# A change to a kernel

A Trainium2 kernel in raw Bass for eight cores. Each change is traced through the code before it is run; then its result is given, and at the end why.

## The inputs

From the reference program:

~~~python
D_MODEL = 1024
BATCH = 1
SEQ = 512
DEPTH = 1
DEC_BATCH = 8
DEC_SEQ = 1
PAST_LEN = 512
PAGE_SIZE = 128
HEAD_DIM = 64
HEADS_PER_GROUP = 4
DIL_GROUPS = ((128, 1), (512, 4), (2048, 16))
N_ATT_GROUPS = len(DIL_GROUPS)
ATT_WIDTH = N_ATT_GROUPS * HEADS_PER_GROUP * HEAD_DIM
ATT_OUT = HEADS_PER_GROUP * HEAD_DIM
QBLOCK = 128
POOL_WINDOWS = (2, 4, 8, 16)
N_POOL_GROUPS = len(POOL_WINDOWS)
POOL_WIDTH = D_MODEL // 2
POOL_GROUP = POOL_WIDTH // N_POOL_GROUPS
POOL_BUF = max(POOL_WINDOWS) - 1
SSM_WIDTH = D_MODEL // 2
SSM_GROUP_CH = 16
SSM_GROUPS = SSM_WIDTH // SSM_GROUP_CH
SSM_STATE = 64
N_BRANCH = 3
IN_COLS = 3 * ATT_WIDTH + POOL_WIDTH + SSM_WIDTH + N_BRANCH * D_MODEL
SPLIT_POINTS = (ATT_WIDTH, 2 * ATT_WIDTH, 3 * ATT_WIDTH,
                3 * ATT_WIDTH + POOL_WIDTH, 3 * ATT_WIDTH + POOL_WIDTH + SSM_WIDTH)
D_FF = ((8 * D_MODEL + 3 * 256 - 1) // (3 * 256)) * 256
ALPHA = (2 * DEPTH) ** 0.25
BETA = (8 * DEPTH) ** -0.25
LN_EPS = 1e-5
~~~

The reference program's inputs, by name, type and shape, before any split over the cores:

~~~text
x_prompt: float32 [1, 512, 1024]
x_sample: float32 [8, 1, 1024]
cache_k_w128: float32 [1, 8, 128, 4, 64]
cache_v_w128: float32 [1, 8, 128, 4, 64]
cache_k_w512: float32 [1, 8, 512, 4, 64]
cache_v_w512: float32 [1, 8, 512, 4, 64]
cache_k_w2048: float32 [1, 8, 512, 4, 64]
cache_v_w2048: float32 [1, 8, 512, 4, 64]
state_pool: float32 [1, 8, 15, 512]
state_ssm_re: float32 [1, 8, 32, 64]
state_ssm_im: float32 [1, 8, 32, 64]
w_in: float32 [1, 1024, 6400]
pool_w: float32 [1, 4, 128, 128]
pool_scale: float32 [1, 512]
ssm_lambda_re: float32 [1, 32, 64]
ssm_lambda_im: float32 [1, 32, 64]
ssm_b_re: float32 [1, 32, 64, 16]
ssm_b_im: float32 [1, 32, 64, 16]
ssm_c_re: float32 [1, 32, 16, 64]
ssm_c_im: float32 [1, 32, 16, 64]
ssm_d: float32 [1, 512]
ssm_log_step: float32 [1, 32]
ssm_w_glu: float32 [1, 512, 512]
w_br_att: float32 [1, 256, 1024]
w_br_pool: float32 [1, 512, 1024]
w_br_ssm: float32 [1, 512, 1024]
w_out: float32 [1, 1024, 1024]
ln1_g: float32 [1, 1024]
ln1_b: float32 [1, 1024]
ffn_w_gate: float32 [1, 1024, 2816]
ffn_w_up: float32 [1, 1024, 2816]
ffn_w_down: float32 [1, 2816, 1024]
ln2_g: float32 [1, 1024]
ln2_b: float32 [1, 1024]
~~~

## The kernel

This version passes the check below. Parts that the changes do not touch are left out, as marked.

~~~python
import math
from contextlib import ExitStack
import numpy as np
import concourse.bass as bass
from concourse import mybir
F32 = mybir.dt.float32
I32 = mybir.dt.int32
ALU = mybir.AluOpType
ACT = mybir.ActivationFunctionType
AX = mybir.AxisListType
P = 128
CORES = 8
D = 1024
SEQ, DEC = 512, 8
KD = D // P
FF = 2816
KF = FF // P
# ... lines 18 to 23 left out
MIX = 512
ATT = N_GROUPS * HEADS * E
COL_K, COL_V, COL_POOL, COL_SSM, COL_GATE = ATT, 2 * ATT, 3 * ATT, 3 * ATT + MIX, 3 * ATT + 2 * MIX
CH = 8
OWN = SEQ // CH
T = OWN + 1
# ... lines 30 to 39 left out
HALF_COLS, QUART = D // 2, D // 4
WIDE = HALF_COLS + QUART
# ... lines 42 to 45 left out
TILES = 4
QUAD = P // TILES
# ... lines 48 to 50 left out
def group_table():
    win = "w_in"
    out = [(f"U{c}", KD, [(win, COL_SSM + P * c)]) for c in range(4)]
    wide = {f"{n}0{h}": [(win, c + P * h)] for n, c in (("K", COL_K), ("V", COL_V)) for h in range(2)}
    out += [("K00", KD, wide["K00"]),
            ("Q", KD, [(win, P * n) for n in range(6)]),
            ("K01", KD, wide["K01"]),
            ("K1", KD, [(win, COL_K + 256 + P * h) for h in range(2)]),
# ... lines 59 to 66 stand in the diff
        out += [(name, k, [(w, P * o) for o in range(4 if name == "GLU" else 8)])]
    for i in range(N_FF - 1):
        out += [(f"FF{i}", KD, [(w, FFW * i + P * q) for q in range(4) for w in ("ffn_w_gate", "ffn_w_up")])]
    out += [(f"FF{N_FF - 1}", KD, [(w, FFW * (N_FF - 1) + P * h) for h in range(2) for w in ("ffn_w_gate", "ffn_w_up")])]
    out += [("DN", KF, [("ffn_w_down", P * o) for o in range(8)])]
    return out
GROUPS = group_table()
INDEX = {name: n for n, (name, _, _) in enumerate(GROUPS)}
BLOCKS_OF = {name: k * len(panels) for name, k, panels in GROUPS}
FIRST = {}
for _name, _, _ in GROUPS:
    FIRST[_name] = sum(BLOCKS_OF[n] for n in FIRST)
N_BLOCKS = sum(BLOCKS_OF.values())
CHUNK = 16
N_CHUNKS = N_BLOCKS // CHUNK
assert N_BLOCKS % CHUNK == 0
# ... lines 83 to 91 stand in the diff
TAKEN_CHUNK, LAST_TAKEN = {}, {}
_whole = _halves = 0
for _name, _k, _panels in GROUPS:
    if _name in ROWS:
        assert FIRST[_name] % CHUNK == 0 and BLOCKS_OF[_name] % CHUNK == 0
        for _c in range(FIRST[_name] // CHUNK, (FIRST[_name] + BLOCKS_OF[_name]) // CHUNK):
# ... lines 98 to 106 stand in the diff
            for _b in range(_k):
                PANEL_OF_CHUNK[(FIRST[_name] + _j * _k + _b) // CHUNK] = (_whole, _halves)
        PANELS[_name] = (0, _halves) if _name in IN_HALVES else (_whole, 0)
VEC = {}
for _name, _n in (("ln1_g", 8), ("ln1_b", 8), ("ln2_g", 8), ("ln2_b", 8), ("pool_scale", 4), ("ssm_d", 4), ("lam_re", 16),
                  ("lam_im", 16), ("log_step", 16), ("h0_re", 16), ("h0_im", 16), ("rfix", 8)):
    _at = sum(s.stop - s.start for s in VEC.values())
    VEC[_name] = slice(_at, _at + _n)
# ... lines 115 to 128 stand in the diff
    starts = {first: count for first, count in AREAS.values()}
    for i in range(N_CHUNKS):
        if i in starts:
            free = list(range(n, n + starts[i])) + free
            n += starts[i]
# ... lines 134 to 136 left out
def build(nc, io):
    ctx = ExitStack()
    with ctx:
# ... lines 140 to 163 left out
        ring_slots = [at(f"ring{n}", [P, CHUNK * P]) for n in range(RING0)]
        vec = at("vec", [P, N_VEC])
        ones = at("ones", [P, P])
        small = at("small", [P, 32])
        tg = at("tg", [P, 3, WIDE])
        stat = at("stat", [P, 2, 6])
# ... lines 170 to 179 left out
        yp = at("yp", [P, 4, T])
# ... lines 181 to 193 left out
        u_ssm = at("u_ssm", [P, 4, CH, T], F32, ring_area("u", region(4 * 4 * CH * T)))
# ... lines 195 to 198 left out
        early = Area(49312)
        ring_area("early", early.start)
        tail = Over(early.start + 4 * CHUNK * P * AREAS["early"][1], early.start + early.end)
        acc = tail.at("acc", [P, 2, 2 * HALF_COLS])
# ... lines 203 to 212 left out
        ust = [early.at(f"ust{n}", [P, 8, T]) for n in range(4)]
# ... lines 214 to 239 left out
        z, wide, m = (late.at(n, [P, WIDE]) for n in ("z", "wide", "m"))
        m_t = late.at("m_t", [P, KD, T])
        xh = late.at("xh", [P, WIDE])
        x1_t = late.at("x1_t", [P, KD, T])
        f_t = late.at("f_t", [P, KF, T])
# ... lines 245 to 248 left out
        ps = ctx.enter_context(nc.psum_tensor("ps", [P, 8, 512], F32))
        sems = {}
        def sem(name):
            if name not in sems:
                sems[name] = ctx.enter_context(nc.semaphore(name))
            return sems[name]
        panel_done, half_done = sem("panel_done"), [sem("half_done0"), sem("half_done1")]
        drained = [sem("drained0"), sem("drained1")]
        tile_done = [sem(f"tile_done{q}") for q in range(TILES)]
        def wait_tiles(engine, n):
            for q in range(TILES):
                engine.wait_ge(tile_done[q], n)
        def wait_panels(engine, count):
# ... lines 262 to 267 left out
        def wait_group(engine, name):
            if name in ROWS:
                wait_tiles(engine, LAST_TILED[name])
            else:
                wait_panels(engine, PANELS[name])
        def slot_of(name):
            return INDEX[name] % 2
        def wait_drained(engine, name):
            engine.wait_ge(drained[slot_of(name)], INDEX[name] // 2 + 1)
        def bank(name, n=0):
            if name in PAIR:
                return ps[:, 4 + 2 * slot_of(name) + n, :]
            return ps[:, 2 * slot_of(name) + n, :]
        def narrow(name, panels, width=T, first=0):
# ... lines 282 to 286 left out
        for i, n in enumerate(slots):
            users.setdefault(n, []).append(i)
        own = x_own[:, :, 1, :]
# ... lines 290 to 296 left out
        def _(sp):
            half = CHUNK * P // 2
            def weights(i):
                turn = users[slots[i]].index(i)
                if turn:
                    before = users[slots[i]][turn - 1]
                    if before in TILED_CHUNK:
                        wait_tiles(sp, TILED_CHUNK[before])
                        if before in TAKEN_CHUNK:
                            sp.wait_ge(sem("taken_done"), TAKEN_CHUNK[before])
                    else:
                        wait_panels(sp, PANEL_OF_CHUNK[before])
                elif i == AREAS["u"][0]:
                    for ct in range(4):
                        sp.wait_ge(sem(f"stacked{ct}"), 16 * 8)
                elif i == AREAS["x"][0]:
                    wait_group(sp, "V01")
                    sp.wait_ge(sem("xbar_done"), 1)
                    sp.wait_ge(sem("own_done"), 2)
                elif i == AREAS["early"][0]:
                    sp.wait_ge(sem("h_done"), 4)
                if i == LATE_CONSTANTS:
                    for t, src in ((g2, "g2"), (b2, "b2")):
                        sp.dma_start(t[:, :], io[src]).then_inc(sem("gb_in"), 16)
                if i < N_CHUNKS - 1:
                    sp.dma_start(ring_slots[slots[i]][:, :], io["stream"][i]).then_inc(sem(f"chunk_in{slots[i]}"), 16)
# ... lines 323 to 333 stand in the diff
                    sp.dma_start(ring_slots[0][:, 0:half], io["stream"][0][:, 0:half]).then_inc(sem("first_in"), 16)
# ... lines 335 to 348 stand in the diff
            sp.wait_ge(sem("y_done"), 2)
            sp.dma_start(io["out_yd"], yout[QUAD - 1::QUAD, HALF_COLS:]).then_inc(sem("y_sent"), 16)
            sp.wait_ge(sem("y_sent"), 32)
        @block.gpsimd
        def _(pool):
            count = [0]
            tt = nc.gpsimd.tensor_tensor
            def link(ins):
                count[0] += 1
                ins.then_inc(sem("pool_seq"), 1)
                pool.wait_ge(sem("pool_seq"), count[0])
            nc.gpsimd.memset(ones[:, :], 1.0)
            nc.gpsimd.memset(small[:, 0:1], EPS)
            nc.gpsimd.memset(qbd[:, :, :, :], 0.0).then_inc(sem("ones_set"), 1)
            nc.gpsimd.memset(u_ssm[:, :, 0:CH - 1, OWN:], 0.0).then_inc(sem("stack_zeros"), 1)
            for n in range(len(X_PIECES)):
                pool.wait_ge(sem(f"x_in{n}"), 16)
            nc.gpsimd.tensor_copy(own, x[:, :, OWN0:COLS]).then_inc(sem("own_done"), 1)
# ... lines 367 to 369 left out
            wait_drained(pool, "V01")
            wait_drained(pool, "KV2")
            for g, (k, v, c) in enumerate(((k0, v0, SEQ), (k1, v1, 2 * OWN), (k2, v2, OWN))):
                nc.gpsimd.tensor_copy(kc[:, :, DK + g:DK + g + 1], k[:, :, c:c + 1])
                link(nc.gpsimd.tensor_copy(vd[:, :, g:g + 1], v[:, :, c:c + 1]))
            for h in range(HEADS):
                r = slice(64 * (h % 2), 64 * (h % 2) + 64)
# ... lines 377 to 382 left out
            for n, tiles in enumerate(((k0, k1, k2), (v0, v1, v2))):
                for g, (t, c) in enumerate(zip(tiles, (OWN0, OWN, 0))):
# ... lines 385 to 387 left out
        def _(pe):
            mm = nc.tensor.matmul
            def tr(out, in_):
                n = in_.partition_size()
                return nc.tensor.transpose(out, in_, ident[0:n, 0:n])
# ... lines 393 to 422 left out
            def gemm(name, blocks, panels):
                if name[0] != "U":
                    start_group(name)
                for j in range(panels):
                    for k in range(blocks):
                        b = FIRST[name] + j * blocks + k
# ... lines 429 to 432 left out
                        if name in IN_HALVES:
                            (col, out), = moves(name, j, k)
                            for g in range(2):
                                r = slice(64 * g, 64 * g + 64)
                                ins = mm(out[r], w[:, r], col, start=k == 0, stop=k == blocks - 1)
                                if k == blocks - 1:
                                    ins.then_inc(half_done[g], 1)
                            continue
                        for col, out in moves(name, j, k):
                            ins = mm(out, w, col, start=k == 0, stop=k == blocks - 1, skip_group_check=name == "POOL")
                    if name == "POOL":
                        c = T * (j % 2) + OWN
                        ins = mm(moves(name, j, 0)[0][1][:, c:c + 1], spool[:, P * j:P * j + P], sel[:, j:j + 1], start=False, stop=True,
                                 skip_group_check=True)
                    if name not in IN_HALVES:
                        ins.then_inc(panel_done, 1)
            def tiled(name):
                if name != "OUT":
                    start_group(name)
                blocks, panels = ROWS[name]
                n = P * panels
                half = n // 2
                dec = QUART
                src = {"BP": yp, "BS": ys, "BA": ya, "OUT": m_t, "DN": f_t}.get(name, x1_t if name[:2] == "FF" else own)
                seeded = name in ("OUT", "DN")
                if name == "DN":
                    residual(name, x1_t)
                order = k_order(name)
                taken = TAKEN.get(name, 0)
                for i, k in enumerate(order):
                    b = FIRST[name] + i * panels
                    c = b // CHUNK
                    if b % CHUNK == 0:
# ... lines 466 to 493 stand in the diff
                            if used:
                                ins.then_inc(tile_done[q], 1)
                    for s in INSIDE.get((name, i), []):
# ... lines 497 to 507 stand in the diff
                        q = 2 * (k // 4) + g
                        mm(bank(name)[QUAD * q:QUAD * q + QUAD, P * (k % 4):P * (k % 4) + P], src[:, k, QUAD * g:QUAD * g + QUAD], eye2[:, :],
                           start=k % 4 == 0, stop=False, skip_group_check=True)
                for k in range(KD):
                    q = k // 2
# ... lines 513 to 539 stand in the diff
                    pe.wait_ge(sem("ft_done"), i - 1)
                c = 6 + i % 2
                for b in range(3 if i < N_FF - 1 else 2):
                    ins = tr(ps[:, c, P * b:P * b + P], fo[:, i % 2, P * b:P * b + P])
                ins.then_inc(sem("f_turned"), 1)
            def stats(n):
                pe.wait_ge(sem("same_in"), 32)
                pe.wait_ge(sem("stat_done"), n + 1)
                for kind, groups in ((0, 2), (1, TILES)):
                    ins = mm(ps[:, 5, 256 + 32 * kind:256 + 32 * kind + 6 * groups], same[:, kind, :],
                             rstat[:, kind, 0:groups, :].rearrange("p j s -> p (j s)"), start=True, stop=True)
                ins.then_inc(sem("stat_spread"), 1)
            def turn_b(ct):
                pe.wait_ge(sem("powers_done"), ct + 1)
                pe.wait_ge(sem("ident_in"), 16)
                if ct:
                    pe.wait_ge(sem("bt_copied"), ct)
                else:
                    wait_drained(pe, "U1")
                for n in range(2):
                    for q in range(4):
                        ins = tr(ps[:, 6 + n, P * q:P * q + P], bps[ct % 2][:, n, q, :, :].rearrange("p c s -> p (c s)"))
                ins.then_inc(sem("bt_turned"), 1)
            def state_in(ct):
                pe.wait_ge(sem("bt_copied"), ct + 1)
                pe.wait_ge(sem(f"stacked{ct}"), 16 * 8)
                if ct:
                    pe.wait_ge(sem("v_copied"), ct)
                else:
                    wait_drained(pe, "U0")
                for q in range(4):
                    for n in range(2):
                        c = 2 * T * (q % 2) + T * n
                        for g in range(2):
                            r = slice(E * g, E * g + E)
                            ins = mm(ps[r, 4 + q // 2, c:c + T], bt[:, n, q, r], ust[ct][:, 2 * q + g, :], start=True, stop=True)
                            if q == 3 and n == 1:
                                ins.then_inc(sem(f"v_formed{g}"), 1)
            def vtok():
                wait_drained(pe, "KV2")
                wait_drained(pe, "V01")
                pe.wait_ge(sem("v_copied"), 4)
                pe.wait_ge(sem("bt_copied"), 4)
                for kt in range(6):
                    for hc in range(2):
                        src = v0[:, hc, P * kt:P * kt + P] if kt < 4 else (v1[:, hc, 0:P] if kt == 4 else v2[:, hc, 0:OWN])
# ... lines 586 to 589 left out
            def scores(hc):
                if hc == 0:
                    pe.wait_ge(sem("vtok_copied"), 1)
                    wait_drained(pe, "KV2")
                    wait_drained(pe, "Q")
# ... lines 595 to 660 left out
            def pool_map():
                pe.wait_ge(sem("pt_copied"), 2)
                wait_drained(pe, "POOL")
# ... lines 664 to 680 left out
            for name, blocks, panels in GROUPS:
                for s, v in needs.get(name, []):
                    pe.wait_ge(sem(s), v)
                if name in ROWS:
# ... lines 685 to 689 left out
                    if name == "BS":
                        start_group("OUT")
                        pe.wait_ge(sem("eye_done"), 1)
                        residual("OUT", own)
                        turn_m()
                    if name[:2] == "FF" and name != "FF0":
# ... lines 696 to 698 left out
                elif name != PAIR[1]:
                    gemm(name, blocks, len(panels))
# ... lines 701 to 704 left out
        def _(act):
            A = nc.scalar.activation
            def load(dst, src, name):
                act.dma_start(dst, src).then_inc(sem(name), 16)
# ... lines 709 to 715 left out
            def loads(n):
# ... lines 717 to 724 left out
                elif n == 2:
                    load(bias[:, :, :], io["bias"], "bias_in")
                    load(dbias[:, :], io["dbias"], "bias_in")
                else:
# ... lines 729 to 734 stand in the diff
                if name[0] == "U":
                    n = int(name[-1])
                    by_step = u_ssm[:, n, :, 0:OWN].rearrange("p (h q) j -> p q h j", h=2)
                    A(by_step[:, 0:2], bank(name)[:, 0:SPLIT].rearrange("p (q h j) -> p q h j", q=2, h=2), ACT.Copy)
                    A(by_step[:, 2:4], bank(name, 1)[:, 0:SPLIT].rearrange("p (q h j) -> p q h j", q=2, h=2), ACT.Copy)
                    A(u_ssm[:, n, CH - 1, OWN:T], bank(name, 1)[:, COLS - SPLIT - 1:COLS - SPLIT], ACT.Copy)
                    A(u_own[:, n, :], bank(name, 1)[:, OWN0 - SPLIT:COLS - SPLIT], ACT.Copy).then_inc(done, 1)
                elif name[:2] in ("K0", "V0"):
                    dst, n = {"K": k0, "V": v0}[name[0]], int(name[-1])
                    A(dst[:, n, 0:SPLIT], bank(name)[:, 0:SPLIT], ACT.Copy)
                    A(dst[:, n, SPLIT:COLS], bank(name, 1)[:, 0:COLS - SPLIT], ACT.Copy).then_inc(done, 1)
                elif name in ("K1", "V1"):
                    A((k1 if name == "K1" else v1)[:, :, :], narrow(name, 2, W1), ACT.Copy).then_inc(done, 1)
                elif name == "KV2":
                    A(k2[:, :, :], narrow(name, 2), ACT.Copy)
                    A(v2[:, :, :], narrow(name, 2, T, 2 * T), ACT.Copy).then_inc(done, 1)
                elif name == "Q":
                    A(q_t[:, :, :], narrow(name, 6), ACT.Copy).then_inc(done, 1)
                elif name == "POOL":
                    both = ps[:, 2 * slot_of(name):2 * slot_of(name) + 2, T:3 * T].rearrange("p b (g t) -> p b g t", g=2)
                    A(upool[:, :, :].rearrange("p (b g) t -> p b g t", g=2), both, ACT.Copy).then_inc(sem("upool_done"), 1)
                elif name[0] == "G" and name != "GLU":
# ... lines 757 to 759 left out
            def bt_copy(ct):
                act.wait_ge(sem("bt_turned"), ct + 1)
                if ct:
                    for g in range(2):
                        act.wait_ge(sem(f"v_formed{g}"), ct)
                A(bt[:, :, :, :].rearrange("p n q s -> p n (q s)"), ps[:, 6:8, :], ACT.Copy).then_inc(sem("bt_copied"), 1)
            def v_copy(ct):
                for g in range(2):
                    act.wait_ge(sem(f"v_formed{g}"), ct + 1)
                if ct:
                    act.wait_ge(sem("v_used"), ct)
                A(vsb[:, :, :].rearrange("p (b q) c -> p b (q c)", b=2), ps[:, 4:6, 0:4 * T], ACT.Copy).then_inc(sem("v_copied"), 1)
            def vtok_copy():
# ... lines 773 to 776 left out
            def exp(hc):
# ... lines 778 to 780 left out
            def turned(hc):
# ... lines 782 to 785 left out
            def decode_exp():
# ... lines 787 to 800 left out
                act.wait_ge(sem("gel_in"), 1)
                A(gtmp[:, :, :], gtmp[:, :, :], ACT.Tanh, scale=math.sqrt(2 / math.pi)).then_inc(sem("gel_tanh"), 1)
            def std(n):
                A(small[:, 16:17], small[:, 0:1], ACT.Sqrt)
# ... lines 805 to 816 stand in the diff
                        ins = A(x1_t[:, k, 0:OWN], ps[:, c, OWN * h:OWN * h + OWN], ACT.Identity, bias=s, scale=g)
                    ins.then_inc(sem("x1_act"), 1)
            def f_tanh(i):
                name = f"FF{i}"
# ... lines 821 to 823 left out
                src = ff_part(name, 0)
                dst = ft[:, i % 2, 0:src.shape[1] * P].rearrange("p (a c) -> p a c", c=P)
                A(dst, src, ACT.Tanh, scale=0.5).then_inc(sem("f_tanh"), 1)
            def f_copy(i):
                act.wait_ge(sem("f_turned"), i + 1)
                c = 6 + i % 2
                if i < N_FF - 1:
                    A(f_t[:, 4 * i:4 * i + 4, 0:OWN].rearrange("p (h b) t -> p b h t", h=2),
                      ps[:, c, 0:2 * P].rearrange("p (b h t) -> p b h t", b=2, h=2), ACT.Copy)
                    A(f_t[:, 4 * i:4 * i + 4, OWN:T], ps[:, c, 2 * P:3 * P].rearrange("p (q r) -> p q r", q=TILES)[:, :, QUAD - 1:QUAD],
                      ACT.Copy).then_inc(sem("ft_done"), 1)
                else:
                    A(f_t[:, 4 * i:4 * i + 2, 0:OWN], ps[:, c, 0:P].rearrange("p (h t) -> p h t", h=2), ACT.Copy)
                    A(f_t[:, 4 * i:4 * i + 2, OWN:T], ps[:, c, P:2 * P].rearrange("p (h r) -> p h r", h=2)[:, :, QUAD - 1:QUAD],
                      ACT.Copy).then_inc(sem("ft_done"), 1)
            def send_kv():
                for n, name in enumerate(("out_k", "out_v")):
                    act.wait_ge(sem("kv_packed"), n + 1)
                    act.dma_start(io[name], (k_out, v_out)[n][:, :, :]).then_inc(sem("kv_sent"), 16)
            def send_rest():
                wait_drained(act, "POOL")
# ... lines 845 to 853 stand in the diff
                else:
                    step[0](*step[1:])
            m_copy()
            std(0)
# ... lines 858 to 868 left out
        def _(dve):
            V = nc.vector
            count = [0]
            told = {}
            def link(ins):
                count[0] += 1
                ins.then_inc(sem("dve_seq"), 1)
                dve.wait_ge(sem("dve_seq"), count[0])
            def tell(ins, name):
                told[name] = told.get(name, 0) + 1
                ins.then_inc(sem(name), 1)
                dve.wait_ge(sem(name), told[name])
# ... lines 881 to 907 left out
            def params():
# ... lines 909 to 912 left out
                def exp(out, a):
# ... lines 914 to 966 left out
            def powers(ct):
                aq, bp = slice(4 * ct, 4 * ct + 4), bps[ct % 2]
                if ct >= 2:
                    dve.wait_ge(sem("bt_turned"), ct - 1)
# ... lines 971 to 998 left out
            def scan(ct):
# ... lines 1000 to 1002 left out
                dve.wait_ge(sem("v_copied"), ct + 1)
# ... lines 1004 to 1015 left out
            def scores(hc):
# ... lines 1017 to 1034 left out
            def gelu():
                dve.wait_ge(sem("y_formed"), TILES)
                for ct in range(4):
                    c = VEC["ssm_d"].start + ct
                    ins = V.scalar_tensor_tensor(gel[:, ct, :], u_own[:, ct, :], vec[:, c:c + 1], ps[:, 6, T * ct:T * ct + T],
# ... lines 1040 to 1043 left out
                tell(V.tensor_tensor(gtmp[:, :, :], gtmp[:, :, :], gel[:, :, :], ALU.mult), "gel_in")
                dve.wait_ge(sem("gel_tanh"), 1)
                tell(V.scalar_tensor_tensor(gel[:, :, :], gtmp[:, :, :], 1.0, gel[:, :, :], ALU.add, ALU.mult), "gel_done")
            def pool_scale():
                dve.wait_ge(sem("pm_formed"), 1)
                s = vec[:, VEC["pool_scale"]].unsqueeze(2).broadcast_to([P, 4, T])
                V.tensor_tensor(yp[:, :, :], ps[:, 5, 0:4 * T].rearrange("p (o t) -> p o t", o=4), s, ALU.mult).then_inc(sem("yp_done"), 1)
            def glu():
                wait_drained(dve, "GLU")
                tell(V.scalar_tensor_tensor(ys[:, :, :], gtmp[:, :, :], 1.0, gel[:, :, :], ALU.add, ALU.mult), "ys_done")
            def branch(name):
                wait_group(dve, name)
                n = "APS".index(name[1])
                wait_drained(dve, ("GA", "GP", "GS")[n])
                done = drained[slot_of(name)]
                if name == "BP":
# ... lines 1060 to 1063 left out
                if name == "BA":
                    V.scalar_tensor_tensor(wide[:, :], tg[:, n, :], 1.0, both_banks(name), ALU.add, ALU.mult).then_inc(done, 1)
                    wait_drained(dve, name)
                    link(V.tensor_tensor(z[:, :], wide[:, :], z[:, :], ALU.add))
                if name == "BS":
                    for i, part in enumerate(PARTS):
                        ins = V.scalar_tensor_tensor(wide[:, part], tg[:, n, part], 1.0, both_banks(name)[:, part], ALU.add, ALU.mult)
                        if i < 2:
                            link(ins)
                        else:
# ... lines 1074 to 1101 stand in the diff
                V.bn_aggr(mv[:, 0, :], ps[:, 5, 256:256 + 12])
                tell(V.bn_aggr(mv[:, 1, :], ps[:, 5, 288:288 + 24]), "var_done")
            def inverse(n):
                dve.wait_ge(sem("std_done"), n + 1)
                link(V.reciprocal(rstd[:, :], std_t[:, :]))
            def norm_first():
# ... lines 1108 to 1131 stand in the diff
                wait_group(dve, name)
                gate, up = ff_part(name, 0), ff_part(name, 1)
                a = gate.shape[1]
                t_, s_, o_ = (t[:, i % 2, 0:a * P].rearrange("p (a c) -> p a c", c=P) for t in (ft, fa, fo))
                link(V.scalar_tensor_tensor(s_, t_, 1.0, gate, ALU.add, ALU.mult))
                if i >= 2:
                    dve.wait_ge(sem("f_turned"), i - 1)
# ... lines 1139 to 1149 stand in the diff
                    if b % CHUNK == 0 or i == first:
                        dve.wait_ge(sem(f"chunk_in{slots[c]}"), 16 * (users[slots[c]].index(c) + 1))
                    if name == "DN" and k % 4 == 0:
                        dve.wait_ge(sem("ft_done"), k // 4 + 1)
                    w = ring_slots[slots[c]][:, P * (b % CHUNK):P * (b % CHUNK) + n]
                    out, token = acc[:, side, 0:n], src[:, k, T - 1:T]
                    if i == 0:
                        older = list(TAKEN).index(name) - 2
                        if older >= 0:
                            wait_group(dve, list(TAKEN)[older])
                        ins = V.tensor_scalar(out, w, token, None, ALU.mult)
                    else:
                        ins = V.scalar_tensor_tensor(out, w, token, out, ALU.mult, ALU.add)
                    if (b + panels) % CHUNK == 0 or i == TAKEN[name] - 1:
                        tell(ins, "taken_done")
                    else:
                        link(ins)
            def norm_last():
                moments(1, "DN")
                dve.wait_ge(sem("gb_in"), 32)
                parts = (slice(0, HALF_COLS), slice(HALF_COLS, WIDE))
                for kind, part in enumerate(parts):
                    V.scalar_tensor_tensor(yout[:, part], both_banks("DN")[:, part], mv[:, kind, 0:1], g2[:, part], ALU.subtract, ALU.mult
                                           ).then_inc(sem("y_scaled"), 1)
                inverse(1)
                for kind, part in enumerate(parts):
                    dve.wait_ge(sem("y_scaled"), kind + 1)
                    V.scalar_tensor_tensor(yout[:, part], yout[:, part], rstd[:, kind:kind + 1], b2[:, part], ALU.mult, ALU.add
                                           ).then_inc(sem("y_done"), 1)
            def averages():
                def step(s):
                    c = P * (s % 4) + OWN * (s // 4)
                    return x[:, :, c:c + OWN]
                def total(g, w=slice(0, OWN)):
# ... lines 1184 to 1189 left out
                for h in range(2):
                    V.tensor_copy(two(h, slice(OWN, T)), x[:, :, SEQ:COLS].unsqueeze(2).broadcast_to([P, KD, 2, 1]))
                V.tensor_tensor(total(0), step(7), step(6), add)
                V.tensor_tensor(total(1), step(5), step(4), add)
                V.tensor_tensor(total(2), step(3), step(2), add)
                link(V.tensor_tensor(total(3), step(1), step(0), add))
# ... lines 1196 to 1198 left out
                V.tensor_tensor(total(3, slice(1, OWN)), total(2, slice(1, OWN)), total(2, slice(0, OWN - 1)), add)
                link(V.tensor_copy(total(3, slice(0, 1)), total(2, slice(0, 1))))
                rfix = vec[:, VEC["rfix"]].rearrange("p (g t) -> p g t", g=4)
                for h in range(2):
                    ins = V.tensor_tensor(two(h, slice(0, 2)), two(h, slice(0, 2)),
                                          rfix[:, 2 * h:2 * h + 2, :].unsqueeze(1).broadcast_to([P, KD, 2, 2]), ALU.mult)
                ins.then_inc(sem("xbar_done"), 1)
            def pool_diff():
                dve.wait_ge(sem("upool_done"), 1)
                for g in range(4):
                    c = 3 * T * (g % 2)
                    ins = V.scalar_tensor_tensor(diff[:, g, :], bank("POOL", g // 2)[:, c:c + T], 1.0 / POOL_W[g], upool[:, g, :],
                                                 ALU.mult, ALU.subtract)
                ins.then_inc(drained[slot_of("POOL")], 1)
# ... lines 1213 to 1217 left out
            spread()
            powers(2)
            scan(0)
            powers(3)
            scan(1)
# ... lines 1223 to 1243 stand in the diff
            branch("BS")
            m_copy()
            take("OUT", 0, TAKEN["OUT"])
            norm_first()
            take("FF0", 0, TAKEN["FF0"])
            for i in range(N_FF):
                if i < N_FF - 1:
                    take(f"FF{i + 1}", 0, 2)
                    swiglu(i)
                    take(f"FF{i + 1}", 2, TAKEN[f"FF{i + 1}"])
                else:
                    take("DN", 0, 2)
                    swiglu(i)
                    take("DN", 2, TAKEN["DN"])
            norm_last()
def core_constants(core):
# ... lines 1260 to 1268 left out
    for h in range(HEADS):
        at = 0
        for g in range(N_GROUPS):
# ... lines 1272 to 1274 left out
            r = slice(64 * (h % 2), 64 * (h % 2) + 64)
# ... lines 1276 to 1279 left out
    dbias = np.stack([-np.array([SLOPE[g][h] for g in group]) * dist * E ** 0.5 for h in range(HEADS)]).astype(np.float32)
# ... lines 1281 to 1338 left out
def weight_stream(a):
    blocks = []
    for name, k, panels in GROUPS:
# ... lines 1342 to 1359 left out
        return np.stack([r.results[c][name] for c in range(CORES)])
# ... lines 1361 to 1380 left out
~~~

## The check

Each version is built for the chip and then run in the instruction-level simulator with its race detector on. The run must end, and the outputs must be finite and agree with the reference within bounds. A version can fail by a data race, a semaphore race, a deadlock, NaN or inf, wrong values, a read of memory that it has not written, or a refusal by the build. The simulator fills memory that was never written with NaN and refuses most reads of bytes that still belong to an earlier tile.

## Change 1, to the kernel above

~~~diff
--- before.py
+++ after.py
@@ -59,8 +59,8 @@
             ("V1", KD, [(win, COL_V + 256 + P * h) for h in range(2)]),
             ("V00", KD, wide["V00"]),
             ("KV2", KD, [(win, c + 512 + P * h) for c in (COL_K, COL_V) for h in range(2)]),
-            ("V01", KD, wide["V01"]),
-            ("POOL", KD, [(win, COL_POOL + P * g) for g in range(4)])]
+            ("POOL", KD, [(win, COL_POOL + P * g) for g in range(4)]),
+            ("V01", KD, wide["V01"])]
     for b, name in ((0, "GA"), (1, "GP"), (2, "GS")):
         out += [(name, KD, [(win, COL_GATE + D * b + P * o) for o in range(8)])]
     for name, w, k in (("BP", "w_br_pool", 4), ("GLU", "ssm_w_glu", 4), ("BA", "w_br_att", 2), ("BS", "w_br_ssm", 4), ("OUT", "w_out", KD)):
@@ -83,9 +83,10 @@
 IN_HALVES = ("Q", "KV2", "GLU")
 ROWS = {name: (k, len(panels)) for name, k, panels in GROUPS
         if name in ("GA", "GP", "GS", "BP", "BS", "BA", "OUT", "DN") or name[:2] == "FF"}
-TAKEN = {"GA": 6, "GP": 6, "GS": 6, "OUT": 6}
+TAKEN = {"GA": 7, "GP": 6, "GS": 8, "BP": 4, "OUT": 5}
 TAKEN.update({f"FF{i}": 6 for i in range(N_FF)})
-TAKEN["DN"] = 18
+TAKEN["FF0"] = 5
+TAKEN["DN"] = 16
 def k_order(name):
     return KORDER if name == "OUT" or name[:2] == "FF" else tuple(range(ROWS[name][0]))
 PANELS, PANEL_OF_CHUNK, TILED_CHUNK, LAST_TILED = {}, {}, {}, {}
@@ -98,9 +99,9 @@
             TILED_CHUNK[_c] = 1 + max([0, *TILED_CHUNK.values(), *LAST_TILED.values()])
             if _c < (FIRST[_name] + TAKEN.get(_name, 0) * len(_panels)) / CHUNK:
                 LAST_TAKEN[_name] = TAKEN_CHUNK[_c] = len(TAKEN_CHUNK) + 1
-        if _name == "DN":
+        if _name in ("OUT", "DN"):
             TILED_CHUNK[_c] += 2
-        LAST_TILED[_name] = TILED_CHUNK[_c] + (_name in TAKEN and _name != "DN")
+        LAST_TILED[_name] = TILED_CHUNK[_c] + (_name in TAKEN and _name not in ("OUT", "DN"))
     else:
         for _j in range(len(_panels)):
             _whole, _halves = _whole + (_name not in IN_HALVES), _halves + (_name in IN_HALVES)
@@ -115,14 +116,14 @@
 N_VEC = sum(s.stop - s.start for s in VEC.values())
 X_PIECES = ((0, 2), (2, 4), (4, 6), (6, 8))
 PAIR = ("U0", "U1")
-IDLE = {"start": 20, "x1": 4}
+IDLE = {"start": 20, "x1": 2}
 AFTER = {"K00": [("bt", 0)], "Q": [("v", 0), ("bt", 1)], "K01": [("v", 1)], "K1": [("bt", 2)], "V1": [("v", 2)], "V00": [("bt", 3)],
-         "KV2": [("v", 3)], "V01": [("vtok",)], "POOL": [("scores", 0)]}
+         "KV2": [("v", 3)], "V01": [("vtok",), ("scores", 0)]}
 INSIDE = {("GA", 3): [("scores", 1)], ("GA", 7): [("turn", 0)], ("GP", 3): [("turn", 1), ("dscores",)], ("GP", 7): [("y",)],
           ("GS", 1): [("dturn",)], ("GS", 2): [("pm",)], ("GS", 4): [("pv",)]}
 TAKEN_SIDE = {name: n % 2 for n, name in enumerate(TAKEN)}
 RING0 = 7
-AREAS = {"u": (9, 1), "x": (18, 2), "early": (21, 4)}
+AREAS = {"u": (9, 1), "early": (20, 4), "x": (25, 2)}
 LATE_CONSTANTS = 45
 def chunk_slots():
     free, slots, n = list(range(RING0)), [], RING0
@@ -323,11 +324,6 @@
                 else:
                     sp.dma_start(ring_slots[slots[i]][:, 0:half], io["stream"][i][:, 0:half]).then_inc(sem(f"chunk_in{slots[i]}"), 16)
                     sp.dma_start(ring_slots[slots[i]][:, half:], io["stream"][i][:, half:]).then_inc(sem("last_in"), 16)
-            def stack(ct):
-                wait_drained(sp, f"U{ct}")
-                sp.wait_ge(sem("stack_zeros"), 1)
-                for g in range(8):
-                    sp.dma_start(ust[ct][:, g, :], u_ssm[16 * g:16 * g + 16, ct, :, :]).then_inc(sem(f"stacked{ct}"), 16)
             sp.dma_start(vec[:, :], io["vec"]).then_inc(sem("vec_in"), 16)
             for n, (k, end) in enumerate(X_PIECES):
                 if n == 0:
@@ -335,14 +331,7 @@
                 if n == 2:
                     sp.dma_start(ring_slots[0][:, half:], io["stream"][0][:, half:]).then_inc(sem("chunk_in0"), 16)
                 sp.dma_start(x[:, k:end, :], io["x"][:, k:end, :]).then_inc(sem(f"x_in{n}"), 16)
-            for i in range(1, RING0):
-                weights(i)
-            stack(0)
-            stack(1)
-            weights(7)
-            stack(2)
-            stack(3)
-            for i in range(8, N_CHUNKS):
+            for i in range(1, N_CHUNKS):
                 weights(i)
             sp.wait_ge(sem("y_done"), 1)
             sp.dma_start(io["out_y"], yout[:, 0:HALF_COLS]).then_inc(sem("y_sent"), 16)
@@ -466,28 +455,35 @@
                         pe.wait_ge(sem(f"chunk_in{slots[c]}"), 16 * (users[slots[c]].index(c) + 1))
                     if name == "OUT" and i % 4 == 0:
                         pe.wait_ge(sem("mt_act"), 1)
-                        pe.wait_ge(sem("mt_dve"), i // 4 + 1)
+                        if i:
+                            pe.wait_ge(sem("mt_dve"), 2)
                     if name == "FF0" and i % 2 == 0:
-                        pe.wait_ge(sem("x1_dve"), 1)
-                        pe.wait_ge(sem(("x1_act", "x1_dve")[i // 2 % 2]), (1, 2, 2, 3)[i // 2])
+                        pe.wait_ge(sem(("x1_act", "x1_dve")[i // 2 % 2]), (1, 1, 2, 3)[i // 2])
+                        if i == 4:
+                            pe.wait_ge(sem("x1_dve"), 2)
                     if name == "DN" and k % 4 == 0:
                         pe.wait_ge(sem("ft_done"), k // 4 + 1)
                     w = ring_slots[slots[c]][:, P * (b % CHUNK):P * (b % CHUNK) + n]
                     first, last = i == 0 and not seeded, i == blocks - 1
                     used = (b + panels) % CHUNK == 0
                     at_ = [half * (q // 2) if name == f"FF{N_FF - 1}" else dec * q for q in range(TILES)]
-                    if name == "DN" and last:
-                        pe.wait_ge(sem("last_in"), 16)
+                    if seeded and last:
+                        if name == "DN":
+                            pe.wait_ge(sem("last_in"), 16)
                         for q in range(TILES):
-                            mm(bank(name, 1)[QUAD * q:QUAD * q + QUAD, 0:dec], src[:, k, T - QUAD:T], w[:, at_[q]:at_[q] + dec],
-                               start=False, stop=True, skip_group_check=True).then_inc(tile_done[q], 1)
+                            ins = mm(bank(name, 1)[QUAD * q:QUAD * q + QUAD, 0:dec], src[:, k, T - QUAD:T], w[:, at_[q]:at_[q] + dec],
+                                     start=False, stop=name == "DN", skip_group_check=True)
+                            if name == "DN":
+                                ins.then_inc(tile_done[q], 1)
+                        if name == "OUT":
+                            closing(name, at_, True)
                     for q in range(TILES):
                         h, g = q // 2, q % 2
                         ins = mm(bank(name)[QUAD * q:QUAD * q + QUAD, 0:half], src[:, k, QUAD * g:QUAD * g + QUAD],
                                  w[:, half * h:half * h + half], start=first, stop=last, skip_group_check=seeded)
-                        if used and (i < taken or name == "DN" and last):
+                        if used and (i < taken or seeded and last):
                             ins.then_inc(tile_done[q], 1)
-                    if i >= taken and not (name == "DN" and last):
+                    if i >= taken and not (seeded and last):
                         for q in range(TILES):
                             ins = mm(bank(name, 1)[QUAD * q:QUAD * q + QUAD, 0:dec], src[:, k, T - QUAD:T], w[:, at_[q]:at_[q] + dec],
                                      start=i == taken and not seeded, stop=last and (name == "DN" or not taken), skip_group_check=seeded or taken > 0)
@@ -497,11 +493,13 @@
                         todo[s[0]](*s[1:])
                     if name == "DN" and i == 8:
                         turn_f(N_FF - 1)
-                    if taken and i == (blocks - 3 if name == "DN" else blocks - 1):
-                        pe.wait_ge(sem("taken_done"), LAST_TAKEN[name])
-                        for q in range(TILES):
-                            mm(bank(name, 1)[QUAD * q:QUAD * q + QUAD, 0:dec], ones[:, 0:QUAD], acc[:, TAKEN_SIDE[name], at_[q]:at_[q] + dec],
-                               start=False, stop=last, skip_group_check=True).then_inc(tile_done[q], 1)
+                    if taken and name != "OUT" and i == (blocks - 3 if name == "DN" else blocks - 1):
+                        closing(name, at_, last)
+            def closing(name, at_, last):
+                pe.wait_ge(sem("taken_done"), LAST_TAKEN[name])
+                for q in range(TILES):
+                    mm(bank(name, 1)[QUAD * q:QUAD * q + QUAD, 0:QUART], ones[:, 0:QUAD], acc[:, TAKEN_SIDE[name], at_[q]:at_[q] + QUART],
+                       start=name not in ("OUT", "DN") and TAKEN[name] == ROWS[name][0], stop=last, skip_group_check=True).then_inc(tile_done[q], 1)
             def residual(name, src):
                 for k in range(KD):
                     for g in range(2):
@@ -513,27 +511,22 @@
                     mm(bank(name, 1)[QUAD * q:QUAD * q + QUAD, P * (k % 2):P * (k % 2) + P], src[:, k, T - QUAD:T], eye2[:, :],
                        start=k % 2 == 0, stop=False, skip_group_check=True)
             def turn_m():
-                pe.wait_ge(sem("m_done"), 1)
-                for b in range(2):
-                    ins = tr(ps[:, 5, P * b:P * b + P], m[:, HALF_COLS + P * b:HALF_COLS + P * b + P])
-                ins.then_inc(sem("m_turned"), 1)
-                for n, c in enumerate((4, 6)):
-                    pe.wait_ge(sem("m_done"), n + 2)
+                for n, c in enumerate((4, 6, 5)):
+                    pe.wait_ge(sem("m_done"), n + 1)
                     for b in range(2):
                         ins = tr(ps[:, c, P * b:P * b + P], m[:, 2 * P * n + P * b:2 * P * n + P * b + P])
                     ins.then_inc(sem("m_turned"), 1)
             def turn_x():
                 pe.wait_ge(sem("xh_done"), 1)
-                for b in range(2):
-                    ins = tr(ps[:, 5, P * b:P * b + P], xh[:, HALF_COLS + P * b:HALF_COLS + P * b + P])
-                ins.then_inc(sem("x_turned"), 1)
-                pe.wait_ge(sem("xh_done"), 2)
                 for b, c in ((0, 4), (1, 6)):
                     tr(ps[:, c, 0:P], xh[:, P * b:P * b + P]).then_inc(sem("x_turned"), 1)
+                pe.wait_ge(sem("xh_done"), 2)
+                for b, c in ((2, 7), (3, 5)):
+                    tr(ps[:, c, 0:P], xh[:, P * b:P * b + P]).then_inc(sem("x_turned"), 1)
                 wait_drained(pe, "OUT")
-                tr(ps[:, 7, 0:P], xh[:, 2 * P:3 * P]).then_inc(sem("x_turned"), 1)
-                pe.wait_ge(sem("x1_dve"), 1)
-                tr(ps[:, 5, 0:P], xh[:, 3 * P:4 * P]).then_inc(sem("x_turned"), 1)
+                for b in range(2):
+                    ins = tr(ps[:, 5, P + P * b:2 * P + P * b], xh[:, HALF_COLS + P * b:HALF_COLS + P * b + P])
+                ins.then_inc(sem("x_turned"), 1)
             def turn_f(i):
                 wait_drained(pe, f"FF{i}")
                 if i >= 2:
@@ -729,6 +722,11 @@
                     load(kc[:, :, 0:DK], io["kc"], "kc_in")
                     load(cv[:, 0:2, :], io["cv"][:, 0:2, :], "cv_in")
                     load(cv[0:DKEYS[2], 2, :], io["cv"][0:DKEYS[2], 2, :], "cv_in")
+            def stack(ct):
+                wait_drained(act, f"U{ct}")
+                act.wait_ge(sem("stack_zeros"), 1)
+                for g in range(8):
+                    act.dma_start(ust[ct][:, g, :], u_ssm[16 * g:16 * g + 16, ct, :, :]).then_inc(sem(f"stacked{ct}"), 16)
             def drain(name):
                 wait_group(act, name)
                 done = drained[slot_of(name)]
@@ -805,12 +803,12 @@
                 act.wait_ge(sem("var_done"), n + 1)
                 A(std_t[:, :], mv[:, :, 1], ACT.Sqrt, bias=small[:, 0:1]).then_inc(sem("std_done"), 1)
             def m_copy():
-                act.wait_ge(sem("m_turned"), 2)
+                act.wait_ge(sem("m_turned"), 1)
                 A(m_t[:, :, 0:OWN].rearrange("p (h b) t -> p b h t", h=2)[:, 0:2],
                   ps[:, 4, 0:2 * P].rearrange("p (b h t) -> p b h t", b=2, h=2), ACT.Copy).then_inc(sem("mt_act"), 1)
             def x1_copy():
                 for b, c in ((0, 4), (2, 7)):
-                    act.wait_ge(sem("x_turned"), b + 2)
+                    act.wait_ge(sem("x_turned"), b + 1)
                     for h in range(2):
                         k = 4 * h + b
                         g, s = (vec[:, VEC[f"ln1_{v}"]][:, k:k + 1] for v in "gb")
@@ -845,9 +843,10 @@
                 act.dma_start(io["out_pool"], upool[:, :, :]).then_inc(sem("pool_sent"), 16)
                 act.wait_ge(sem("h_done"), 4)
                 act.dma_start(io["out_h"], hfin[:, :, :, :]).then_inc(sem("h_sent"), 16)
-            for step in ("U0", (loads, 0), "U1", (loads, 1), "U2", (loads, 2), "U3", (loads, 3), "K00", (bt_copy, 0), "Q", (v_copy, 0),
+            for step in ("U0", (stack, 0), "U1", (stack, 1), (loads, 0), (loads, 1), "U2", (stack, 2), (loads, 2), "U3", (stack, 3), (loads, 3),
+                         "K00", (bt_copy, 0), "Q", (v_copy, 0),
                          (bt_copy, 1), "K01", (v_copy, 1), "K1", (bt_copy, 2), "V1", (v_copy, 2), "V00", (bt_copy, 3), "KV2", (v_copy, 3),
-                         "V01", (vtok_copy,), "POOL", (exp, 0), (exp, 1), "GA", (send_kv,), (turned, 0), (turned, 1), (decode_exp,),
+                         "POOL", "V01", (vtok_copy,), (exp, 0), (exp, 1), "GA", (send_kv,), (turned, 0), (turned, 1), (decode_exp,),
                          "GP", (gelu,), (send_rest,), (decode_turned,), (ya_copy,), "GS", "GLU"):
                 if isinstance(step, str):
                     drain(step)
@@ -1074,28 +1073,23 @@
                             ins.then_inc(done, 1)
                             wait_drained(dve, name)
                         tell(V.scalar_tensor_tensor(m[:, part], wide[:, part], 0.25, z[:, part], ALU.mult, ALU.add), "m_done")
-            PARTS = (slice(HALF_COLS, WIDE), slice(0, QUART), slice(QUART, HALF_COLS))
-            def decode_column(ready, src, dst):
-                dve.wait_ge(sem(ready), 1)
+            PARTS = (slice(0, QUART), slice(QUART, HALF_COLS), slice(HALF_COLS, WIDE))
+            def decode_column(ready, count, src, dst):
+                dve.wait_ge(sem(ready), count)
                 view = src.rearrange("p (b q r) -> p q b r", b=2, q=TILES)[:, :, :, QUAD - 1]
                 return view, dst[:, :, T - 1].rearrange("p (q b) -> p q b", q=TILES)
             def m_copy():
-                view, dst = decode_column("m_turned", ps[:, 5, 0:2 * P], m_t)
-                V.tensor_copy(dst, view).then_inc(sem("mt_dve"), 1)
-                dve.wait_ge(sem("m_turned"), 3)
+                dve.wait_ge(sem("m_turned"), 2)
                 V.tensor_copy(m_t[:, :, 0:OWN].rearrange("p (h b) t -> p b h t", h=2)[:, 2:4],
                               ps[:, 6, 0:2 * P].rearrange("p (b h t) -> p b h t", b=2, h=2)).then_inc(sem("mt_dve"), 1)
+                view, dst = decode_column("m_turned", 3, ps[:, 5, 0:2 * P], m_t)
+                V.tensor_copy(dst, view).then_inc(sem("mt_dve"), 1)
             def moments(n, name):
                 dve.wait_ge(sem("same_in"), 32)
-                if name == "DN":
-                    wait_tiles(dve, LAST_TILED[name] - 1)
-                    V.bn_stats(stat[:, 1, :], bank(name, 1)[:, 0:QUART])
-                    wait_group(dve, name)
-                    link(V.bn_stats(stat[:, 0, :], bank(name)[:, 0:HALF_COLS]))
-                else:
-                    wait_group(dve, name)
-                    V.bn_stats(stat[:, 0, :], bank(name)[:, 0:HALF_COLS])
-                    link(V.bn_stats(stat[:, 1, :], bank(name, 1)[:, 0:QUART]))
+                wait_tiles(dve, LAST_TILED[name] - 1)
+                V.bn_stats(stat[:, 1, :], bank(name, 1)[:, 0:QUART])
+                wait_group(dve, name)
+                link(V.bn_stats(stat[:, 0, :], bank(name)[:, 0:HALF_COLS]))
                 tell(V.tensor_tensor(rstat[:, :, :, :], stat[:, :, :].unsqueeze(2).broadcast_to([P, 2, TILES, 6]),
                                      mask[:, :, :].unsqueeze(3).broadcast_to([P, 2, TILES, 6]), ALU.mult), "stat_done")
                 dve.wait_ge(sem("stat_spread"), n + 1)
@@ -1108,24 +1102,26 @@
                 moments(0, "OUT")
                 inverse(0)
                 for i, part in enumerate(PARTS):
-                    kind = 1 if i == 0 else 0
+                    kind = i // 2
                     ins = V.tensor_scalar(xh[:, part], both_banks("OUT")[:, part], mv[:, kind, 0:1], rstd[:, kind:kind + 1],
                                           ALU.subtract, ALU.mult)
                     if i < 2:
                         ins.then_inc(sem("xh_done"), 1)
                     else:
                         ins.then_inc(drained[slot_of("OUT")], 1)
-                view, dst = decode_column("x_turned", ps[:, 5, 0:2 * P], x1_t)
-                g, b = (vec[:, VEC[f"ln1_{c}"]].rearrange("p (q b) -> p q b", q=TILES) for c in "gb")
-                link(V.tensor_tensor(dst, view, g, ALU.mult))
-                tell(V.tensor_tensor(dst, dst, b, ALU.add), "x1_dve")
-                for b, c in ((1, 6), (3, 5)):
-                    dve.wait_ge(sem("x_turned"), b + 2)
+                def main(b, c):
+                    dve.wait_ge(sem("x_turned"), b + 1)
                     for h in range(2):
                         k = 4 * h + b
                         g, s = (vec[:, VEC[f"ln1_{v}"]][:, k:k + 1] for v in "gb")
                         ins = V.tensor_scalar(x1_t[:, k, 0:OWN], ps[:, c, OWN * h:OWN * h + OWN], g, s, ALU.mult, ALU.add)
                     ins.then_inc(sem("x1_dve"), 1)
+                main(1, 6)
+                view, dst = decode_column("x_turned", 5, ps[:, 5, P:3 * P], x1_t)
+                g, b = (vec[:, VEC[f"ln1_{c}"]].rearrange("p (q b) -> p q b", q=TILES) for c in "gb")
+                link(V.tensor_tensor(dst, view, g, ALU.mult))
+                V.tensor_tensor(dst, dst, b, ALU.add).then_inc(sem("x1_dve"), 1)
+                main(3, 5)
             def swiglu(i):
                 name = f"FF{i}"
                 dve.wait_ge(sem("f_tanh"), i + 1)
@@ -1139,11 +1135,15 @@
                 V.tensor_tensor(o_, s_, up, ALU.mult).then_inc(drained[slot_of(name)], 1)
             def take(name, first, last):
                 blocks, panels = ROWS[name]
-                n, side, src = P * panels, TAKEN_SIDE[name], {"D": f_t, "F": x1_t, "G": own, "O": m_t}[name[0]]
+                n, side, src = P * panels, TAKEN_SIDE[name], {"D": f_t, "F": x1_t, "G": own, "O": m_t, "B": yp}[name[0]]
                 if name == "GA":
                     dve.wait_ge(sem("own_done"), 1)
                 if name == "OUT":
-                    dve.wait_ge(sem("mt_dve"), 1)
+                    dve.wait_ge(sem("mt_dve"), 2)
+                if name == "FF0":
+                    dve.wait_ge(sem("x1_dve"), 2)
+                if name == "BP":
+                    dve.wait_ge(sem("yp_done"), 1)
                 for i, k in list(enumerate(k_order(name)))[first:last]:
                     b = FIRST[name] + i * panels
                     c = b // CHUNK
@@ -1223,21 +1223,24 @@
             averages()
             scan(2)
             scan(3)
+            take("GA", 0, 5)
             pool_diff()
             dve.wait_ge(sem("bias_in"), 32)
             scores(0)
-            take("GA", 0, 3)
+            take("GA", 5, 6)
             scores(1)
             normalise(0)
-            take("GA", 3, 6)
+            take("GA", 6, 7)
             normalise(1)
             take("GP", 0, 4)
             decode()
             take("GP", 4, 6)
             take("GS", 0, 1)
             gelu()
-            take("GS", 1, 6)
+            take("GS", 1, 5)
             pool_scale()
+            take("GS", 5, 8)
+            take("BP", 0, 4)
             branch("BP")
             glu()
             branch("BA")
~~~

### Trace

**Step 1. Hunks in order.**
- GROUPS: POOL moves ahead of V01, so INDEX, FIRST, slots and panel counts change.
- TAKEN: GA 7, GP 6, GS 8, BP 4 (new), OUT 5, FF0 5, DN 16.
- TILED_CHUNK / LAST_TILED: OUT now gets DN's `+= 2` and loses the taken `+1`.
- IDLE, AFTER, AREAS: `early` at chunk 20, `x` at 25; `scores 0` follows V01.
- SP: `stack` is removed; one loop loads chunks 1 onwards.
- `tiled`: OUT's waits on `mt_dve` and FF0's on `x1_dve`/`x1_act` change; OUT's last step is reordered; `closing` is new.
- `turn_m`, `turn_x`: new order and banks (4, 6, 5; 4, 6, 7, 5).
- ACT: gains `stack`; `m_copy` and `x1_copy` thresholds and the step order change.
- DVE: PARTS, `m_copy`, `moments`, `norm_first`, `take` (source `yp`) and the call order change.

**Step 2. Group order.** The blocks are U 0-31, K00 to 47, Q to 95, K01 to 111, K1 to 127, V1 to 143, V00 to 159, KV2 to 191, POOL to 223, V01 to 239. GA still starts at 240 = 15·16, so the asserts hold. POOL is index 11 (slot 1, count 6) and V01 is index 12 (slot 0, count 7). The ACT list drains "POOL", then "V01", as PE runs them. POOL's `drained` increment comes from `pool_diff`, after `upool_done`, so ACT's read of banks 2 and 3 is covered as well. The body of `start_group` is left out.

**Step 3. Can `take("GA", 0, 5)` before `pool_diff` block?** It needs chunks 15, 16 and 17 (k = 0..4, two k per chunk). It waits on their `chunk_in`, not on GA's matmuls. The printed part of `chunk_slots` puts new slots at the front of `free`; the pop is left out. If slots rotate, those chunks replace 7, 8 and 9, which belong to K1, V1 and V00, all before POOL on PE. No printed edge returns to `pool_diff`.

**Step 4. `stack` on ACT.** `wait_drained(act, f"U{ct}")` follows ACT's own drain of that group, and `stack_zeros` is still waited for. Each `stacked{ct}` gets 8 × 16 = 128, which matches `16 * 8`. SP at chunk 9 waits for all four, and U0..U3 need only chunks 0 and 1. No cycle appears.

**Step 5. AREAS.** Chunk 20 waits for `h_done` 4. The printed `ust` reads precede it through `v_formed` and `v_copied`. Chunk 25 keeps the waits for V01, `xbar_done` and `own_done`. How `ring_area` numbers its slots is left out, as are some buffers in `early`, so this place stays undecided.

**Step 6. TAKEN without OUT.**
- GA has 4 chunks. PE increments each `tile_done[q]` at i = 1, 3, 5 (main) and 7 (the decode product, since 7 >= 7), then in `closing`: 5. The table says 4 + 1. Equal.
- GS is taken whole: four main increments plus `closing`, 5. Its closing product is the first in bank 1, and `TAKEN[name] == ROWS[name][0]` gives start.
- BP has 4 k and 8 panels, so 2 chunks: 2 + 1 = 3. Equal. `yp_done` precedes its read of `yp`, and the sides alternate GA 0, GP 1, GS 0, BP 1, OUT 0, FF0 1.
- FF0 has TAKEN 5. `taken_done` is told at i = 1, 3 and 4; 40/16 = 2.5 marks three chunks. Equal.

**Step 7. Does the count for DN still hold?** DN has 22 k and 8 panels, so 11 chunks. Increments come at odd i from 1 to 19 (10), `closing` at i = 19 (11), the last decode product (12, kept by `if name == "DN": ins.then_inc(...)`) and the last main product (13). The table says 11 + 2 = 13. Equal.

**Step 8. Does OUT fit the same `+= 2`?** OUT has 8 k and 8 panels: 64 blocks, 4 chunks, and TAKEN 5. Let B be the count before OUT.
- i = 1: `used`, i < 5, main increments: B+1.
- i = 3: the same: B+2.
- i = 5: `i >= taken and not (seeded and last)`, and the decode product increments: B+3.
- i = 7, last: the decode product has no increment, because that branch is guarded by `name == "DN"`. `closing(name, at_, True)` increments once per q: B+4. The main product passes `used and (i < taken or seeded and last)`: B+5.
- The later `closing` call is excluded by `name != "OUT"`.

The table sets OUT's chunks to B+1..B+4, then `if _name in ("OUT", "DN"): TILED_CHUNK[_c] += 2` makes the last B+6. `LAST_TILED` adds nothing for OUT, so it is B+6. PE issues 5 and the table expects 6. The earlier form gave 4 + 1 = 5, which agreed with its decode, closing and main increments. The printed `residual` has no increment that could supply the sixth.

**Step 9. Who waits for the sixth?** In `moments(0, "OUT")`, `wait_tiles(dve, LAST_TILED[name] - 1)` asks for B+5, which arrives only after the final main product. The `bn_stats` of bank 1 runs. Then `wait_group(dve, name)` asks for B+6 on all four `tile_done`.

The next increments can only come from FF0 on PE. `turn_x` opens with `pe.wait_ge(sem("xh_done"), 1)`, and `xh_done` comes from `norm_first` after `moments`. FF0's i = 0 also waits for `x1_act` 1, which ACT gives only after `x_turned`. Neither can happen while DVE stands in `moments`. DVE waits for PE, and PE waits for DVE.

Could the body of `start_group` increment `tile_done`? That body is left out, but the passing table matched the printed increments exactly, which leaves no room for such an increment.

**Step 10. Remaining places.** `turn_m` gives `m_turned` 1, 2, 3 for banks 4, 6, 5. ACT takes 1 and DVE takes 2 then 3, which fits. OUT waits for `mt_dve` 2 at i = 4, and `take("OUT")` waits for 2 as well. KORDER is left out, so which k the first four use is not printed.

In `turn_x`, `x_turned` reaches 1 (bank 4), 2 (bank 6), 3 (bank 7), 4 (bank 5) and 5 (the pair). ACT waits for 1 and 3, and DVE waits for 2, 5 and 4. The pair writes bank 5 while DVE reads it only after 5, so the PSUM collision rule (the Trainium skill's "PSUM — Partial Sum Buffer": two engines in one bank and quadrant at once is an error) is respected there. All of this lies behind the stalled wait in any case.

SP also waits on the table: reusing the slot of OUT's last chunk asks for B+6, so later loads stall too.

**Step 11. Weighing.** The missing increment in OUT is independent of schedule: DVE asks each `tile_done` for one more than PE can give before DVE moves on. The possible race in the area order of step 5 rests on lines left out and ranks below it. The forecast is a hang in `moments(0, "OUT")`, with PE held at `xh_done` and ACT at `var_done`.

Verdict before the run: it deadlocks (chance of passing: 4 in 100).

### Result

The version deadlocked.

~~~text
DeadlockException: Deadlock detected!
simulate(): machine quiescent with 38 timeline(s) still parked — deadlock:
  core 0 I-1530: parked on SemWait { wait: SyncWait { sync_type: semaphore, id: 182, ant_name: Some("stat_done"), wait_mode: sem_ge_imm, wait_value: Some(1), wait_reg: None }, receive_overhead_ns: 29 }
  core 0 I-2233: parked on SemWait { wait: SyncWait { sync_type: semaphore, id: 205, ant_name: Some("var_done"), wait_mode: sem_ge_imm, wait_value: Some(1), wait_reg: None }, receive_overhead_ns: 8 }
[cut]
~~~

## Trying a fix

Steps 8 and 9 found this: the table gives `OUT` six counts, PE issues five. `stat_done` 1 holds PE in `stats(0)`, before the `xh_done` wait; `var_done` 1 holds ACT's `std(0)`. The shown part omits DVE's wait. The table must match the five increments.

~~~diff
--- before.py
+++ after.py
@@ -101,5 +101,5 @@
                 LAST_TAKEN[_name] = TAKEN_CHUNK[_c] = len(TAKEN_CHUNK) + 1
         if _name in ("OUT", "DN"):
-            TILED_CHUNK[_c] += 2
+            TILED_CHUNK[_c] += 1 + (_name == "DN")
         LAST_TILED[_name] = TILED_CHUNK[_c] + (_name in TAKEN and _name not in ("OUT", "DN"))
     else:
~~~

With B the count before OUT, the last chunk and LAST_TILED become B+5, the final main product. LAST_TILED - 1 is B+4, the closing product, so bank 1 is complete when bn_stats reads it. DN keeps 13. Later groups count from the corrected base. The remaining risk is a second fault after moments, in the reordered turn_x and norm_first or in a ring slot reused late; the printed counts and banks there agree. Chance of passing: 85 in 100.

The patched version passed the check.

The pass confirms that five counts suffice for OUT in this check; nothing was run on a chip. The patch cures the fault and gives up nothing: as the changed `moments` intends, its `bn_stats` of bank 1 may start after `closing`, where the six-count table held it until the last main product, and DN keeps its two extra counts. The printed lines show no other place to mend. The moved `stack`, the new areas and the new TAKEN values were each never tested alone.

## Why change 1 failed

The rule is in the code: `wait_ge` may not ask for more than the increments that can come before the waiter moves on. Before the change OUT had one extra count over its 4 chunks, and its last decode product incremented without a guard on the name. The Trainium skill's "Debugging Trainium Hangs" names unsatisfiable semaphore waits as a usual cause, so a chip would hang too (not run).

The trace in hindsight. Step 8 decided it, and its count holds.

Step 2 is false: "K00 to 47". K00 has one panel, so it ends at 39; Q ends at 87, KV2 at 167, POOL at 199, V01 at 207. "GA still starts at 240 = 15·16" should read 208 = 13·16; the asserts still hold.

Step 3 is false with it: "chunks 15, 16 and 17" are 13, 14 and 15. If slots rotate, they replace 5, 6 and 7 (Q with K01, K1, V1), not "7, 8 and 9"; these groups too come before POOL on PE.

Step 11 is false: "PE held at `xh_done`". PE is parked on `stat_done`, in `stats(0)`; that this call stands ahead of `turn_x` rests on left-out lines and on the message.

Steps 3 and 5 leaned on left-out slot code, and step 9 on an inference about `start_group`; the deadlock bears out that inference. The pass of the patched version shows that the area order of step 5 holds in this check.

To carry over. When a group joins a special case of a precomputed semaphore table, count its increments in every branch, guards on the other group's name included, and compare the total with the table's last value.
